# A change to a kernel

A Trainium2 kernel in raw Bass. Each change is traced through the code before it is run; then its result is given, and at the end why.

## The inputs

From the reference program:

~~~python
D_MODEL = 1024
BATCH = 1
SEQ = 512
DEPTH = 2
F32 = jnp.float32
N_MIXERS = 4
N_META = 16
EXPAND = 2
D_INNER = EXPAND * D_MODEL
RMS_EPS = 1e-6
LN_EPS = 1e-5
ROPE_THETA = 10000.0
Q_BLOCK = 128
HY_SHORT = 3
HY_EMB = 33
HY_BANDS = (HY_EMB - 1) // 2
HY_HIDDEN = 64
HY_SHORT_DECAY_PCT = 0.3
HY_LONG_DECAY_PCT = 1.5
HY_DECAY_TARGET = 1e-2
HY_FILTER_EPS = 1e-6
DA_HEAD_DIM = 64
DA_V_DIM = 2 * DA_HEAD_DIM
DA_HEADS = D_INNER // DA_V_DIM
DA_QK = DA_HEADS * 2 * DA_HEAD_DIM
DA_NORM_EPS = 1e-5
GDN_HEAD_DIM = 128
GDN_V_HEADS = D_INNER // GDN_HEAD_DIM
GDN_K_HEADS = GDN_V_HEADS // 2
GDN_QK = GDN_K_HEADS * GDN_HEAD_DIM
GDN_SHORT = 3
GDN_CHUNK = 64
CF_WIDTH = 31
N_A = (DEPTH + 3) // N_MIXERS
N_B = (DEPTH + 2) // N_MIXERS
N_C = (DEPTH + 1) // N_MIXERS
N_D = DEPTH // N_MIXERS
DEPTH_2 = 1
HEAD_DIM = 64
NEG_INF = -1e30
Q_BLOCK_2 = 64
A_HEADS = 8
IDX_HEADS = 8
IDX_DIM = 32
DSA_TOPK_MAX = 256
B_HEADS = 8
B_KV_HEADS = 2
B_GROUP = B_HEADS // B_KV_HEADS
CMP_LEN = 32
def setup_inputs(seed=0):
    out = dict(first_inputs(seed))
    for name, value in second_inputs(seed + 1).items():
        if name != "x":
            out[name + "_2"] = value
    return out
def setup_inputs(seed=0):
    import zlib
    import numpy as np
    out = dict(_drawn_inputs(seed))
    spreads = {}
    factors = {'hy_f_b1': 8.0,
     'hy_f_b2': 6.544,
     'hy_f_b3': 5.294,
     'hy_f_freq': 6.596,
     'da_subln': 3.635,
     'norm_mix_2': 4.785,
     'pe_k_2': 8.0,
     'w1_k_2': 2.672,
     'w2_k_2': 2.895,
     'pe_v_2': 3.696,
     'norm_ffn_2': 2.826,
     'b_group_2': 5.207,
     'b_expert_2': 6.355,
     'norm_final_2': 2.825}
    for name, (base, spread) in spreads.items():
        noise = np.random.default_rng([zlib.crc32(name.encode()), seed]).standard_normal(out[name].shape)
        drawn = base * np.exp(spread * noise) if base else spread * noise
        out[name] = jnp.asarray(drawn.astype(out[name].dtype))
    for name, factor in factors.items():
        out[name] = (out[name] * factor).astype(out[name].dtype)
    return out
~~~

## The kernel

This version passes the check below. Parts that the changes do not touch are left out, as marked.

~~~python
import math
import numpy as np
import concourse.bass as bass
from concourse import mybir
from contextlib import ExitStack
F32 = mybir.dt.float32
F32R = mybir.dt.float32r
I32 = mybir.dt.int32
U32 = mybir.dt.uint32
ALU = mybir.AluOpType
ACT = mybir.ActivationFunctionType
AX = mybir.AxisListType
T = 528
# ... lines 14 to 22 left out
NP, NX = 24, 16
# ... lines 24 to 28 left out
class Signals:
    def __init__(self):
        self.handles, self.counts, self.table = {}, {}, {}
    def mark(self, name, *event):
        return self.step(name, event, 1)
    def land(self, name, *event):
        return self.step(name, event, 16)
    def step(self, name, event, by):
        self.counts[name] = self.counts.get(name, 0) + by
        self.table[name, event] = self.counts[name]
        return self.handles.get(name), by
    def reached(self, name, event):
        if self.handles:
            return self.table[name, event]
        return self.table.get((name, event), 0)
# ... lines 44 to 46 left out
    def wait_ge(self, name, *event):
        self.until(name, self.signals.reached(name, event))
# ... lines 49 to 55 left out
    def then_inc(self, handle, by):
        return self
# ... lines 58 to 67 left out
def hi_part(e, hi, src, scale=1.0):
    return e.activation(hi, src, ACT.Copy, bias=0.0, scale=scale)
def lo_part(e, lo, src, hi):
    return e.tensor_tensor(lo, src, hi.bitcast(F32), ALU.subtract)
# ... lines 72 to 90 left out
def build(nc, stack, I, C, out):
    S = Signals()
    mark, land = S.mark, S.land
# ... lines 94 to 98 left out
    def plan(name, *aps):
        first[name] = len(chunks)
        for ap in aps:
# ... lines 102 to 104 left out
            chunks.append(ap)
# ... lines 106 to 169 left out
    NR, NS = 3, 2
    RING = BASE
    raw = [sb(f"wraw{i}", [128, 2048], F32, RING + 8192 * i) for i in range(NR)]
    whi = [sb(f"whi{i}", [128, 2048], F32R, RING + 8192 * (NR + i)) for i in range(NS)]
    wlo = [sb(f"wlo{i}", [128, 2048], F32R, RING + 8192 * (NR + NS + i)) for i in range(NS)]
    upcoming = {}
# ... lines 176 to 179 left out
    def lo_by(i):
        pool = i % 3 == 0 and i != DAO + 1
        if i == first["w1", "v"]:
            pool = False
        elif first["gate", "a", 2] < i <= first["gate", "b", 3] + 1:
            pool = False
        elif first["vgw"] <= i < first["cmp"]:
            pool = i in (first["ki"], first["ka"]) or i > first["gate", "a", 0]
        return ("w.lo.pool", i) if pool else ("w.lo.vec", i)
    def raw_of(i):
        k, c, _ = chunks[i]
        x = raw[i % NR] if i < EX else ex_raw[(i - EX) % ER]
        return x[:, 0:k * c]
    def landing(i):
        if i < EX:
            return f"w.raw{i % NR}"
        return f"w.gather{(i - EX) % ER}" if gathered(i) else f"w.expert{(i - EX) % ER}"
    DAO = first["dao", 0]
    ASIDE = (first["da", 0, 1], first["da", 0, 2], DAO + 2, first["vgw"], first["qi"], first["ki"], first["ka"])
    aside = []
    def split_of(i):
        k, c, _ = chunks[i]
        x = (whi[i % NS], wlo[i % NS])
        if i in ASIDE:
            x = aside[ASIDE.index(i)]
        return [y[:, 0:k * c] for y in x]
    def parts(i):
        return [y.rearrange("p (k c) -> p k c", k=chunks[i][0]) for y in split_of(i)]
    def unsplit(i):
        return raw_of(i).rearrange("p (k c) -> p k c", k=chunks[i][0])
    def each_chunk(engine, last):
        while upcoming[engine] <= min(last, len(chunks) - 1):
# ... lines 212 to 219 stand in the diff
            mix_over(w)
            if i >= EX + 14:
                w.wait_ge("ro.act", "hnt", 3)
            elif i >= EX + 12:
                w.wait_ge("hnd")
            elif i >= EX + 10:
                w.wait_ge("ro.pe", "logits")
        elif i >= NR:
            w.wait_ge(*lo_by(i - NR))
    def sync_weights(e, w, last):
        for i in each_chunk("sync", last):
# ... lines 231 to 234 left out
            dst = raw_of(i).rearrange("p (k c) -> p k c", k=k)
            for where, src in pieces:
                e.dma_start(where(dst), src).then_inc(*land(landing(i), i))
    def gather_weights(e, w, last):
        for i in each_chunk("gather", last):
# ... lines 240 to 243 left out
            dst = raw_of(i).rearrange("p (k c) -> p k c", k=k)
            e.indirect_dma_start(where(dst), None, src, bass.IndirectOffsetOnAxis(index, 0), bounds_check=src.shape[0] - 1,
                                 oob_is_err=False).then_inc(*land(landing(i), i))
    def scalar_weights(e, w, last):
        for i in each_chunk("scalar", min(last, EX - 1)):
            w.wait_ge(landing(i), i)
            if i >= NS and i not in ASIDE:
                w.wait_ge("w.done", next(x for x in range(i - NS, -1, -NS) if x not in ASIDE))
            if i == first["vgw"]:
                all_split(w)
            elif i == first["qi"]:
                w.wait_ge("w.done", DAO + 2)
            elif i == first["ki"]:
# ... lines 257 to 277 stand in the diff
    HN = at
    hn_h, hn_l = (sb(n, [128, 8, T], F32R, HN + 16896 * i) for i, n in enumerate(("hn_h", "hn_l")))
    at += 2 * 16896
    HT = at
    hT = sb("hT", [128, 8, T], F32, at)
    at += 16896
    ident = sb("ident", [128, 128], F32, at)
# ... lines 285 to 287 left out
    vec = sb("vec", [128, VECN], F32, at + 1536)
# ... lines 289 to 293 left out
    ps = stack.enter_context(nc.psum_tensor("ps", [128, 8, 512], F32))
    bank = [ps[:, i, :] for i in range(8)]
# ... lines 296 to 304 left out
    col, V, VPLACE = 0, {}, []
    for name, ap, n in VROWS:
        if col % 128 + n > 128:
            col = (col // 128 + 1) * 128
        V[name] = vec[:, col:col + n]
        VPLACE.append((ap, col // 128, col % 128, n))
# ... lines 311 to 368 left out
    def scalar_inputs(e, w):
        w.wait_ge("in.pool", "ident")
        hi_part(e, identr[:], ident[:]).then_inc(*mark("in.act", "identr"))
        w.wait_ge("in.pool", "rc")
        act(e, rc[:, 4:5], eps6, ACT.Sqrt).then_inc(*mark("in.act", "table"))
        w.wait_ge("in.act", "table")
# ... lines 375 to 384 left out
            e.tensor_copy(vec[:, 128 * b:128 * b + n], vectors_at(b)).then_inc(*mark("in.vec", "vec"))
    def vector_biases(e, w):
        ts(e, hb, V["b_in"][:, 48:64], 0.5, None, ALU.mult).then_inc(*mark("in.vec", "hb"))
        e.tensor_tensor(mb, V["conv_w1"], V["b_in"][:, 0:48], ALU.mult).then_inc(*mark("in.vec", "mb0"))
        w.wait_ge("in.vec", "mb0")
        e.tensor_tensor(mb, mb, V["conv_b"], ALU.add).then_inc(*mark("in.vec", "mb"))
# ... lines 391 to 426 left out
    def scalar_norm0(e, w):
# ... lines 428 to 432 left out
        for k in range(8):
            w.wait_ge("n0.vec", "scaled", k)
            hi_part(e, halves(hn_h[:, k, :]), scaled_in(k)).then_inc(*mark("n0.act", "hi", k))
    def vector_scaled(e, w, k):
# ... lines 437 to 445 left out
        e.scalar_tensor_tensor(scaled_in(k), halves(hT[:, k, :]), V["pre0"][:, k:k + 1], pairs[3][:, :, 0:264], ALU.mult,
                               ALU.mult).then_inc(*mark("n0.vec", "scaled", k))
    def vector_norm0(e, w):
        vector_scaled(e, w, 0)
        vector_scaled(e, w, 1)
        for k in range(8):
            w.wait_ge("n0.act", "hi", k)
            lo_part(e, halves(hn_l[:, k, :]), scaled_in(k), halves(hn_h[:, k, :])).then_inc(*mark("n0.vec", "lo", k))
# ... lines 454 to 484 left out
    for j in range(8):
        if 2 <= j <= 4:
            HY.append(("net", j - 2, len(HY)))
# ... lines 488 to 507 left out
    def tensor_hyena(e, w):
        for kind, x, step in HY:
# ... lines 510 to 526 left out
            w.wait_ge(*lo_by(n))
# ... lines 528 to 545 left out
    def scalar_hyena(e, w):
        for kind, x, step in HY:
            w.wait_ge("in.vec", "mb")
            if kind == "net":
                w.wait_ge("hy.vec", "angle", x)
                act(e, hid0[:, 0:530], fa[:], ACT.Sin).then_inc(*mark("hy.act", "net", x))
                if x == 2:
                    first_norm_over(w)
                    w.wait_ge("hy.act", "net", 2)
                    for hi, src in hdn_pieces(slice(0, 64)):
                        hi_part(e, hi, src).then_inc(*mark("hy.act", "hdn"))
# ... lines 557 to 559 left out
    def scalar_unit(e, w, x, step):
        last = first["hyo", 0] - 1
# ... lines 562 to 572 left out
        if s < 3:
# ... lines 574 to 578 left out
            act(e, halves(u[:, 1:T + 1]), src, ACT.Identity, bias=V["b_in"][:, q:q + 1]).then_inc(*mark("hy.act", "u", x))
            act(e, halves(cc[:]), src, ACT.Identity, bias=mb[:, q:q + 1],
                scale=V["conv_w1"][:, q:q + 1]).then_inc(*mark("hy.act", "evicted", x))
        else:
# ... lines 583 to 585 left out
            act(e, halves(cc[:]), src, ACT.Identity, bias=V["b_in"][:, 48 + c:49 + c]).then_inc(*mark("hy.act", "evicted", x))
# ... lines 587 to 590 left out
            e.scalar_tensor_tensor(x, y, -c, x, ALU.mult, ALU.add).then_inc(*mark("vec"))
# ... lines 592 to 597 left out
        for kind, x, step in HY:
# ... lines 599 to 614 left out
    def vector_unit(e, w, x):
        j, s, h = x
        c, q = 2 * j + h, 16 * s + 2 * j + h
        if x == (5, 1, 0):
            w.wait_ge("hy.act", "hdn")
            for (hi, src), (lo, _) in zip(hdn_pieces(slice(0, 64)), hdn_pieces(slice(64, 128))):
                lo_part(e, lo, src, hi).then_inc(*mark("hy.vec", "hdn"))
# ... lines 622 to 624 left out
        if s == 3:
            e.scalar_tensor_tensor(cc[:], th[h][:], 1.0, cc[:], ALU.add, ALU.mult).then_inc(*mark("hy.vec", "silu", x))
            w.wait_ge("hy.vec", "silu", x)
            e.scalar_tensor_tensor(gg[:, c, :], gg[:, c, :], 0.5, cc[:], ALU.mult, ALU.mult).then_inc(*mark("hy.vec", "done", x))
# ... lines 629 to 637 left out
    def gpsimd_hyena(e, w):
        last = first["hyo", 0] - 1
# ... lines 640 to 642 left out
        for kind, x, step in HY:
# ... lines 644 to 647 left out
            if x == (6, 0, 0):
                w.wait_ge("hy.act", "net", 2)
                first_norm_over(w)
                for y, part in zip((mats_h, mats_l), C["mats"]):
                    e.dma_start(flat(y[0][:]), part[:, 0:1064]).then_inc(*land("mats0"))
# ... lines 653 to 657 left out
    def sync_hyena(e, w):
        last = first["hyo", 0] - 1
# ... lines 660 to 932 left out
        hi, lo, src = (flh[i], fll[i], fsum[i][:]) if i < 2 else (flx[0:9], flx[0:9], fsum[i][0:9])
        w.wait_ge("cv.act", "fl", c, i)
        lo_part(e, lo[:], src, hi[:]).then_inc(*mark("cv.vec", "fl", c, i))
    def tensor_freq(e, w, c, z, part):
# ... lines 937 to 954 left out
        for slot in range(2):
# ... lines 956 to 959 left out
            for t, ((tiles, left_), kind) in enumerate(terms):
# ... lines 961 to 964 left out
                last = e.matmul(out, lhsT=left_, rhs=x[:, kind, :], start=False, stop=t == len(terms) - 1)
# ... lines 966 to 1040 left out
    def scalar_out(e, w, c, h):
        w.wait_ge("cv.vec" if c == 7 else "cv.pool", "y", c, h)
        hi_part(e, yh[:, 2 * c + h, :], gg[:, 2 * c + h, :]).then_inc(*mark("cv.act", "y", c, h))
# ... lines 1044 to 1054 left out
    def vector_skip(e, w, c, h):
# ... lines 1056 to 1058 left out
        e.scalar_tensor_tensor(v, v, V["skip"][:, ch:ch + 1], y_of(c, h), ALU.mult, ALU.add).then_inc(*mark("cv.vec", "skip", c, h))
# ... lines 1060 to 1067 left out
    def gpsimd_out(e, w, c, h):
# ... lines 1069 to 1071 left out
        lo_part(e, yl[:, ch, :], g, yh[:, ch, :]).then_inc(*mark("cv.pool", "yl", c, h))
# ... lines 1073 to 1198 left out
    def gpsimd_head(e, w):
        w.wait_ge(*lo_by(HEAD - 1))
# ... lines 1201 to 1203 left out
    def gpsimd_conv(e, w):
        w.wait_ge("hy.pool", "vv", (7, 2, 1))
        w.wait_ge("hy.vec", "done", (7, 2, 1))
        w.wait_ge(*lo_by(HEAD - 2))
# ... lines 1208 to 1213 left out
        w.wait_ge(*lo_by(HEAD))
# ... lines 1215 to 1218 left out
        for i in range(1, 3):
            for y, part in zip((mats_h, mats_l), C["mats"]):
                e.dma_start(flat(y[1][:, 2 * i - 2:2 * i]), part[:, 1064 * i:1064 * i + 1064]).then_inc(*land(f"mats{i}"))
# ... lines 1222 to 1255 left out
    A = FREE
# ... lines 1257 to 1279 left out
    def sync_hyo(e, w):
# ... lines 1281 to 1285 left out
        w.wait_ge(*lo_by(first["hyo", 5]))
        w.wait_ge(*lo_by(first["hyo", 7]))
        e.dma_start(cs_t[:], C["rope"][0]).then_inc(*land("rope"))
        e.dma_start(sn_t[:], C["rope"][1]).then_inc(*land("rope"))
        sync_weights(e, w, first["da", 1, 0] + 1)
    def tensor_hyo(e, w):
# ... lines 1292 to 1295 left out
        for m in range(8):
# ... lines 1297 to 1300 left out
            w.wait_ge(*lo_by(n))
# ... lines 1302 to 1331 left out
    def scalar_hyo(e, w):
        scalar_weights(e, w, first["hyo", 1])
        conv_over(w)
        for m in range(8):
# ... lines 1336 to 1340 left out
            if m == 6:
                w.wait_ge("in.pool", "eps")
                act(e, stat[:, 40:41], eps6, ACT.Sqrt).then_inc(*mark("hyo.act", "table"))
# ... lines 1344 to 1346 left out
    def vector_tile(e, w, m, i):
# ... lines 1348 to 1353 left out
        ts(e, oT[:, m, c], out_half(m, i), V["post0"][:, m:m + 1], None, ALU.mult).then_inc(*mark("hyo.vec", "evicted", m, i))
# ... lines 1355 to 1358 left out
    def vector_hyo(e, w):
        conv_over(w)
        for m in range(8):
# ... lines 1362 to 1368 left out
            if m == 3:
# ... lines 1370 to 1373 left out
                ts(e, stat[:, 3:4], V["subln"], 0.5 * (1.0 - LAM_INIT), None, ALU.mult).then_inc(*mark("hyo.vec", "lam1"))
# ... lines 1375 to 1381 left out
    def vector_low(e, w, z, k):
        c = slice(*HALF[z])
        w.wait_ge("n1.act", "hi", z, k)
        e.scalar_tensor_tensor(hn_l[:, k, c], hT[:, k, c], V["pre1"][:, k:k + 1], hn_h[:, k, c].bitcast(F32), ALU.mult,
# ... lines 1386 to 1399 left out
    def scalar_step(e, w, z, k):
        c = slice(*HALF[z])
        w.wait_ge("n1.vec", "h", z, k)
        hi_part(e, hn_h[:, k, c], hT[:, k, c], V["pre1"][:, k:k + 1]).then_inc(*mark("n1.act", "hi", z, k))
        w.wait_ge("w.done", first["hyo", 7])
        act(e, sq8[:, k, c], hT[:, k, c], ACT.Square).then_inc(*mark("n1.act", "sq", z, k))
    og = sb("og", [128, 16, L], F32, A)
    at = A + 32768
    qk_h, qk_l, vt_h, vt_l, zb = [], [], [], [], []
    for i in range(2):
        qk_h.append(sb(f"qk_h{i}", [128, L + T], F32R, at))
        qk_l.append(sb(f"qk_l{i}", [128, L + T], F32R, at + 4160))
        vt_h.append(sb(f"vt_h{i}", [128, 5, 128], F32R, at + 8320))
        vt_l.append(sb(f"vt_l{i}", [128, 5, 128], F32R, at + 10880))
        zb.append(sb(f"zb{i}", [128, L], F32, at + 13440))
# ... lines 1415 to 1426 left out
    at += 2112 + 1024
    assert at <= TOP
    spare = [RING + 8192 * i + 4096 for i in range(7)]
    cs_t, sn_t, qr0, qs0, p1a, p1b, ov = (sb(f"sp{i}", [128, T], F32, s) for i, s in enumerate(spare))
    p1 = [p1a, p1b]
    sc = [ps[:, 2 + 2 * m:4 + 2 * m, :] for m in range(2)]
# ... lines 1433 to 1441 stand in the diff
    values = ov[:, 16:T].rearrange("p (j d) -> p j d", j=4)
    QR, QS = (qr0, qr1), (qs0, qs1)
    def on(engines, *x):
        return ("on", engines, *x)
    DA = [("unit", 0, s, i) for s in range(3) for i in range(2)]
    DA += [("unit", 0, 3, 0), ("norm", 0), ("unit", 0, 3, 1), ("plain", 0, 0), ("plain", 0, 1), ("z", 0, 3, 0), ("rotated", 0, 0), ("silu", 0, 0), ("z", 0, 3, 1),
           ("rotated", 0, 1), ("silu", 0, 1), ("v16", 0), ("turn_v", 0), ("low_v", 0)]
    for h in range(15):
        for i in range(4):
            if i == 1 and h:
                DA.append(("pv", h - 1))
            if h < 15:
                DA.append(("unit", h + 1, i, 0))
# ... lines 1455 to 1468 stand in the diff
                DA.append(("unit", h + 1, i, 1))
            DA.append(("weigh", h, i))
            if i == 3 and h < 15:
# ... lines 1472 to 1478 stand in the diff
                DA.append(("rotated", h + 1, i - 1))
    def of(kind, *heads):
# ... lines 1481 to 1497 stand in the diff
    da_turn = {x: n for n, x in enumerate(x for x in DA_OF["T"] if x[0] in ("turn_v", "turn_p", "normal"))}
    da_turn_at = list(da_turn)
    def unit_free(w, h, s, i):
        if h or s:
            h, s = (h, s - 1) if s else (h - 1, 3)
            w.wait_ge("da.vec" if s == 3 else "da.act", "unit", h, s, i)
    def turn_free(w, x):
        if da_turn[x]:
            was, *of = da_turn_at[da_turn[x] - 1]
            w.wait_ge("da.vec", {"turn_v": "v0", "turn_p": "pT", "normal": "normal"}[was], *of)
# ... lines 1508 to 1511 left out
    def sync_da(e, w):
        for kind, h, *of in DA_OF["S"]:
            if kind != "unit":
# ... lines 1515 to 1517 left out
            if s < 2 and i == 1:
                width = unit_at(s, i)[0]
                w.wait_ge("da.act", "unit", h, s, 1)
                if h:
                    w.wait_ge("da.vec", "turned", h - 1, s)
# ... lines 1523 to 1526 left out
    def tensor_first(e, w, s, i, k):
# ... lines 1528 to 1530 left out
        w.wait_ge(*lo_by(n))
        w.wait_ge("n1.vec", "lo", i, k)
        t = mm3(e, first_bank(s, i)[:, 0:half], (wh[:, k, :], wl[:, k, :]), (hn_h[:, k, a:a + half], hn_l[:, k, a:a + half]), k == 0, k == 7)
        if k == 7:
            t.then_inc(*(mark("w.done", n) if i else mark("da.pe", "unit", 0, s)))
# ... lines 1536 to 1558 left out
    def tensor_da(e, w):
        tensor_first_head(e, w)
        for x in DA_OF["T"]:
# ... lines 1562 to 1565 left out
            elif kind == "unit" and (h or of[0] == 3):
# ... lines 1567 to 1571 left out
                w.wait_ge(*lo_by(n))
# ... lines 1573 to 1580 left out
                else:
                    t.then_inc(*mark("da.pe", "unit", h, s))
            elif kind == "v16":
                w.wait_ge("da.act", "unit", h, 2, 1)
# ... lines 1585 to 1588 left out
            elif kind == "turn_v":
                w.wait_ge("da.act", "unit", h, 2, 1)
# ... lines 1591 to 1596 left out
            elif kind == "scores":
                i, = of
                w.wait_ge("da.vec", "qk", h, 0)
                w.wait_ge("da.vec", "qk", h, 1)
# ... lines 1601 to 1603 left out
                qk = (qk_h[b], qk_l[b])
                for y in range(2):
                    ks = slice(L + 264 * y, L + 264 * y + 264)
                    for l, r in ((0, 0), (0, 1), (1, 0)):
                        for m in range(2):
                            c = slice(64 * m, 64 * m + 64)
                            t = e.matmul(sc[m][:, y, 0:264], lhsT=qk[l][c, q], rhs=qk[r][c, ks], start=(l + r == 0), stop=(l == 1))
                            if y and l:
                                t.then_inc(*mark("da.pe", "scores", h, i, m))
            elif kind == "turn_p":
# ... lines 1614 to 1625 left out
                e.transpose(mbank[0:16, c], p[:, 0:16], ident[:]).then_inc(*mark("da.pe", "p16", h, i))
            elif kind == "pv":
# ... lines 1628 to 1635 left out
                t.then_inc(*mark("da.pe", "pv", h))
            elif kind == "mean_sq":
                w.wait_ge("da.act", "sq", h)
                for j in range(4):
                    t = e.matmul(mbank[:, 384 + j:385 + j], lhsT=sq[b][:, 128 * j:128 * j + 128], rhs=ones[:, 0:1], start=True, stop=True)
                t.then_inc(*mark("da.pe", "ms", h))
# ... lines 1642 to 1647 stand in the diff
            elif kind == "part":
                tensor_part(e, w, of[0], h)
    def dao_bank(m):
        return bank[m % 6]
    def tensor_part(e, w, m, k):
        n = first["dao", m]
# ... lines 1654 to 1665 stand in the diff
            t.then_inc(*mark("w.done", n))
    def tensor_normal(e, w, h, b):
        w.wait_ge("da.vec", "rms", h // 4)
        for j in range(4):
            t = e.matmul(b[:, 128 * j:128 * j + 128], lhsT=ms[:, 4 * h + j:4 * h + j + 1].broadcast_to([128, 128]), rhs=ident[:], start=True, stop=True)
        t.then_inc(*mark("da.pe", "normal", h))
    def vector_normal(e, w, h, b):
        w.wait_ge("da.pe", "normal", h)
        w.wait_ge("da.vec", "og", h)
        e.tensor_tensor(og[:, h, :], og[:, h, :], b, ALU.mult).then_inc(*mark("da.vec", "normal", h))
    def scalar_first(e, w, s, i):
# ... lines 1677 to 1680 left out
        else:
            w.wait_ge("da.pe", "unit", 0, s)
        act(e, (QR[0], QR[1], ov)[s][:, sl], first_bank(s, i)[:, 0:half], ACT.Copy,
            scale=0.125 if s == 0 else 1.0).then_inc(*mark("da.act", "unit", 0, s, i))
    def scalar_first_head(e, w):
# ... lines 1686 to 1700 left out
            scalar_first(e, w, s, 1)
        scalar_weights(e, w, first["da", 1, 0])
        w.wait_ge("n1.pe", "sum")
        act(e, rt2, bank[6][:, 304:309], ACT.Sqrt, bias=eps6, scale=1.0 / D).then_inc(*mark("n1.act", "sqrt"))
        act(e, stat[:, 41:42], eps6, ACT.Exp).then_inc(*mark("n1.act", "table"))
        for z in range(2):
# ... lines 1707 to 1712 stand in the diff
            b = h % 2
            if kind == "z" or kind == "unit" and h:
                s, i = of
                n = first["da", h, s]
                width, half, a = unit_at(s, i)
                sl = slice(half * i, half * i + half)
                src = pbank[i][:, 0:half]
                scalar_weights(e, w, min(n + 1, first["dao", 0] - 1))
                if s == 3:
                    w.wait_ge("da.vec", "unit", h, s, i)
                elif i:
                    w.wait_ge("w.done", n)
                else:
                    w.wait_ge("da.pe", "unit", h, s)
                if s < 2:
                    if h:
                        w.wait_ge("da.vec", "qk", h - 1, s)
                    act(e, QR[s][:, sl], src, ACT.Copy, scale=0.125 if s == 0 else 1.0).then_inc(*mark("da.act", "unit", h, s, i))
                elif s == 2:
# ... lines 1732 to 1734 left out
                    act(e, ov[:, sl], src, ACT.Copy).then_inc(*mark("da.act", "unit", h, s, i))
                else:
                    if h or i:
                        w.wait_ge("da.vec", "silu", *((h, 0) if i else (h - 1, 1)))
                    act(e, tz[:], zb[b][:, sl], ACT.Tanh, scale=0.5).then_inc(*mark("da.act", "unit", h, s, i))
            elif kind == "rotated":
# ... lines 1741 to 1743 left out
                w.wait_ge("da.vec", "turned", h, s)
                if h >= 2:
                    w.wait_ge("da.pe", "scores", h - 2, 3, 1)
                hi_part(e, qk_h[b][:, d], QR[s][:, 0:width]).then_inc(*mark("da.act", "qk", h, s))
            elif kind == "turn_v":
                w.wait_ge("da.vec", "v0", h)
                if h >= 2:
                    w.wait_ge("da.pe", "pv", h - 2)
                hi_part(e, vt_h[b][:, 0:4, :], values).then_inc(*mark("da.act", "v", h))
            elif kind == "v16":
# ... lines 1754 to 1756 left out
                if h >= 2:
                    w.wait_ge("da.pe", "pv", h - 2)
                hi_part(e, vM[b][0:16], mbank[0:16, 384:512], rt2[0:16, 0:1]).then_inc(*mark("da.act", "v16", h))
            elif kind == "scores":
# ... lines 1761 to 1768 left out
            elif kind == "weigh":
# ... lines 1770 to 1774 left out
            elif kind == "turn_p":
# ... lines 1776 to 1778 left out
                if h:
                    w.wait_ge("da.pe", "pv", h - 1)
                hi_part(e, pT_h[:, :, c], tbank.rearrange("p (j q) -> p j q", j=4)).then_inc(*mark("da.act", "pT", h, i))
                if i == 3:
                    w.wait_ge("da.pe", "p16", h, 3)
                    if h == 0:
                        w.wait_ge("da.pool", "gaps")
                    hi_part(e, pM[0:16], mbank[0:16, :]).then_inc(*mark("da.act", "pM", h))
            elif kind == "pv":
                w.wait_ge("da.pe", "pv", h)
                act(e, og[:, h, :], mbank, ACT.Copy).then_inc(*mark("da.act", "og", h))
                if h >= 2:
                    w.wait_ge("da.pe", "ms", h - 2)
# ... lines 1792 to 1797 stand in the diff
                w.wait_ge("da.vec", "normal", h)
                w.wait_ge("w.done", DAO - 1)
                hi_part(e, ogh[:, h, :], og[:, h, :]).then_inc(*mark("dao.act", "hi", h))
            elif kind == "mean_sq" and h % 4 == 3:
                c = ms[:, 4 * h - 12:4 * h + 4]
                w.wait_ge("da.vec", "ms", h)
                act(e, c, c, ACT.Sqrt, bias=eps5, scale=1.0 / 128).then_inc(*mark("da.act", "rms", h // 4))
    def vector_da(e, w):
# ... lines 1806 to 1822 left out
        for kind, h, *of in DA_OF["V"]:
            b = h % 2
            if kind == "z" or kind == "unit" and h:
# ... lines 1826 to 1828 left out
                if s == 3:
# ... lines 1830 to 1832 left out
                    else:
                        w.wait_ge("da.pe", "unit", h, s)
                    w.wait_ge("n1.act", "r", 0)
                    w.wait_ge("n1.act", "r", 1)
                    e.tensor_tensor(zb[b][:, sl], pbank[i][:, 0:256], rrb[:, 16 + 256 * i:272 + 256 * i], ALU.mult).then_inc(*mark("da.vec", "unit", h, s, i))
            elif kind == "silu":
                i, = of
                sl = slice(256 * i, 256 * i + 256)
                w.wait_ge("da.act", "unit", h, 3, i)
                e.scalar_tensor_tensor(zb[b][:, sl], tz[:], 1.0, zb[b][:, sl], ALU.add, ALU.mult).then_inc(*mark("da.vec", "silu", h, i))
            elif kind == "plain":
                s, = of
                width = L if s == 0 else T
                w.wait_ge("da.pool", "rope", h, s)
                e.tensor_tensor(QR[s][:, 0:width], QR[s][:, 0:width], QS[s][:, 0:width], ALU.add).then_inc(*mark("da.vec", "first", s))
            elif kind == "rotated":
# ... lines 1849 to 1851 left out
                w.wait_ge("da.pool", "rope", h, s)
                if h == 0:
# ... lines 1854 to 1856 left out
                    e.tensor_tensor(QR[s][:, 0:width], QR[s][:, 0:width], rrb[:, T - width:T], ALU.mult).then_inc(*mark("da.vec", "turned", h, s))
                else:
                    e.tensor_tensor(QR[s][:, 0:width], QR[s][:, 0:width], QS[s][:, 0:width], ALU.add).then_inc(*mark("da.vec", "turned", h, s))
                w.wait_ge("da.act", "qk", h, s)
                lo_part(e, qk_l[b][:, d], QR[s][:, 0:width], qk_h[b][:, d]).then_inc(*mark("da.vec", "qk", h, s))
# ... lines 1862 to 1865 left out
            elif kind == "low_v":
                w.wait_ge("da.act", "v", h)
                lo_part(e, vt_l[b][:, 0:4, :], values, vt_h[b][:, 0:4, :]).then_inc(*mark("da.vec", "v", h))
                if h == 0 and s == 1:
                    for t in (cs_t, sn_t):
                        e.tensor_tensor(t[:], t[:], rrb[:], ALU.mult).then_inc(*mark("n1.vec", "rope"))
# ... lines 1872 to 1875 left out
            elif kind == "scores":
# ... lines 1877 to 1880 left out
                if h or i >= 2:
                    w.wait_ge("da.pe", "p16", *((h, i - 2) if i >= 2 else (h - 1, i + 2)))
                for m in range(2):
                    w.wait_ge("da.pe", "scores", h, i, m)
                    e.tensor_reduce(mx[:, m:m + 1], sc[m][:, :, 0:264], AX.XY, ALU.max, negate=True).then_inc(*mark("da.vec", "max", h, i, m))
            elif kind == "weigh":
# ... lines 1887 to 1893 left out
            elif kind == "weighed":
# ... lines 1895 to 1899 left out
            elif kind == "turn_p":
# ... lines 1901 to 1903 left out
                lo_part(e, pT_l[:, :, c], tbank.rearrange("p (j q) -> p j q", j=4), pT_h[:, :, c]).then_inc(*mark("da.vec", "pT", h, i))
                if i == 3:
                    w.wait_ge("da.act", "pM", h)
                    lo_part(e, pM[32:48], mbank[0:16, :], pM[0:16]).then_inc(*mark("da.vec", "pM", h))
            elif kind == "pv":
                w.wait_ge("da.act", "og", h)
                w.wait_ge("da.vec", "silu", h, 1)
# ... lines 1911 to 1916 stand in the diff
                    w.wait_ge("da.act", "rms", h // 4)
                    e.reciprocal(c, c).then_inc(*mark("da.vec", "rms", h // 4))
            elif kind == "normal":
                vector_normal(e, w, h, tbank)
            elif kind == "last":
# ... lines 1922 to 1932 stand in the diff
                    w.wait_ge("da.pe", "pv", 15)
                w.wait_ge("dao.act", "hi", h)
                lo_part(e, ogl[:, h, :], og[:, h, :], ogh[:, h, :]).then_inc(*mark("dao.vec", "lo", h))
    def gpsimd_da(e, w):
        w.wait_ge("n1.act", "r", 0)
        for x in (*vM, pM[:]):
            e.memset(x.bitcast(F32), 0.0).then_inc(*mark("da.pool", "gaps"))
        w.own("da.pool")
        for kind, h, *of in DA_OF["G"]:
# ... lines 1942 to 1947 left out
            elif kind == "turn_p" and of[0] == 3:
# ... lines 1949 to 1953 left out
            if kind == "unit":
                s, i = of
                lo_weights(e, w, "pool", min(first["da", h, s] + 1, first["dao", 0] - 1))
                if s < 2 and i == 1:
                    width = unit_at(s, i)[0]
                    c = slice(T - width, T)
                    w.wait_ge("rope")
                    if h:
                        w.wait_ge("n1.vec", "rope")
                    w.wait_ge(f"swap{s}", h)
                    e.tensor_tensor(QR[s][:, 0:width], QR[s][:, 0:width], cs_t[:, c], ALU.mult).then_inc(*mark("da.pool", "rope", h, s))
                    e.tensor_tensor(QS[s][:, 0:width], QS[s][:, 0:width], sn_t[:, c], ALU.mult).then_inc(*mark("da.pool", "rope", h, s))
# ... lines 1966 to 1972 left out
    aside.append([sb("aside3h", [128, 768], F32R, A + 92160), sb("aside3l", [128, 768], F32R, A + 29184)])
    aside.append(aside[2])
    aside.append([sb(f"aside4{x}", [128, 1024], F32R, A + 83968 + 4096 * j) for j, x in enumerate("hl")])
    swaps = sb("swaps", [128, 2, 128], F32, A + 24576 + 3392)
    aside.append([sb("aside5h", [128, 1024], F32R, A + 61952), sb("aside5l", [128, 1024], F32R, A + 40960)])
# ... lines 1978 to 2006 left out
    def tensor_dao(e, w):
# ... lines 2008 to 2012 left out
        w.wait_ge(*lo_by(n))
# ... lines 2014 to 2038 left out
    def scalar_dao(e, w):
        all_split(w)
        for m in range(8):
            scalar_weights(e, w, weights_beside(m))
            if m == 5:
                act(e, st2[:, 8:9], eps6, ACT.Sqrt).then_inc(*mark("dao.act", "table"))
# ... lines 2045 to 2049 left out
    def vector_dao_tile(e, w, m, i=None):
# ... lines 2051 to 2056 left out
        ts(e, oT2[:, m, c], dao_out(m, i), V["post1"][:, m:m + 1], None, ALU.mult).then_inc(*mark("dao.vec", "evicted", *tile(m, i)))
# ... lines 2058 to 2067 left out
                e.tensor_copy(pf[:], pi[:]).then_inc(*mark("vec"))
# ... lines 2069 to 2089 left out
    def gpsimd_dao(e, w):
# ... lines 2091 to 2099 left out
        for m in range(8):
            lo_weights(e, w, "pool", weights_beside(m))
            if m in (1, 3):
                w.wait_ge("dao.act", "sin", m)
                ts(e, tabs[:, m, :], tabs[:, m, :], frq[:, m:m + 1], None, ALU.mult).then_inc(*mark("dao.pool", "table", m))
    def tables_there(w):
        w.wait_ge("dao.act", "sin", 2)
        w.wait_ge("dao.pool", "table", 1)
        w.wait_ge("dao.pool", "table", 3)
# ... lines 2109 to 2128 left out
    assert B + 51200 <= TOP
# ... lines 2130 to 2179 left out
    def left(w, x):
        if x == 0:
            w.wait_ge("px.act", "left", 0)
        elif x < 9:
            w.wait_ge("px.vec", "turned", PX[x][2])
# ... lines 2185 to 2196 left out
    def tensor_project_part(e, w, x, k, z=None):
# ... lines 2198 to 2201 left out
        w.wait_ge(*lo_by(n))
# ... lines 2203 to 2241 left out
    def vector_parts(e, w, rot):
        x = rotated_at[rot]
        hi, lo, tab, scale, _ = ROT[rot]
# ... lines 2245 to 2247 left out
        else:
            w.wait_ge("n2.vec", "table", tab + 1)
# ... lines 2250 to 2261 left out
    def scalar_project(e, w, x):
# ... lines 2263 to 2268 left out
        elif x > 9 and rot is not None and ROT[rot][4]:
            left(w, x)
            hi_part(e, ROT[rot][4][0], turning(rot)[0][:]).then_inc(*mark("px.act", "plain", rot))
    def scalar_rotated(e, w, rot):
# ... lines 2273 to 2280 left out
        hi_part(e, ROT[rot][0], src).then_inc(*mark("px.act", "turned", rot))
# ... lines 2282 to 2311 left out
    def vector_project(e, w, x):
# ... lines 2313 to 2323 left out
        elif x in values_at:
            e.tensor_tensor(vraw[x][:], b, rr2[:], ALU.mult).then_inc(*mark("px.vec", "left", x))
        else:
            r = turning(rot)[0]
            if rot >= 10:
                w.wait_ge("px.vec", "turned", rot - 2)
# ... lines 2330 to 2335 left out
        hi, lo = ROT[rot][0:2]
# ... lines 2337 to 2536 left out
                    e.scalar_tensor_tensor(tabs_r[:, t, :], tabs[:, t, :], 1.0, rr2[:], ALU.mult, ALU.mult).then_inc(*mark("n2.vec", "table", t))
# ... lines 2538 to 2634 left out
    def quarter(x, m):
        return x[:, 512 * m:512 * m + 512]
# ... lines 2637 to 2745 left out
    def weighed(w, n, r):
# ... lines 2747 to 2775 left out
        to, of = place_of(n, 0)
# ... lines 2777 to 2780 left out
        to, of = place_of(n, 1)
        w.wait_ge("at.pe", "turned", n, 1)
        place_free(w, n)
        e.tensor_copy(to, of).then_inc(*mark("at.vec", "turned", n))
# ... lines 2785 to 3428 left out
    def vector_router(e, w):
# ... lines 3430 to 3485 left out
        earlier, up_to = scan[1][:, 15:47], scan[1][:, 16:48]
# ... lines 3487 to 3526 left out
        table = bank[6][:, 0:2 * NP]
# ... lines 3528 to 3607 left out
        e.scalar_tensor_tensor(s, s, 1.0, b[:, 0:256], ALU.add, ALU.mult).then_inc(*mark("mo.vec", "silu", n))
# ... lines 3609 to 3825 left out
        upcoming.update(sync=0, gather=0, scalar=0, vec=0, pool=0, choose=0)
    begin()
    for engine in (sync, scalar, vector, gpsimd, tensor):
        engine(Dry(), Waits(Dry(), S))
    for name in S.counts:
        S.handles[name] = stack.enter_context(nc.semaphore("s_" + name.replace(".", "_")))
# ... lines 3832 to 3854 left out
    lo, hi = math.log(1e-2) / 1.5, math.log(1e-2) / 0.3
    deltas = np.abs(np.linspace(lo, hi, E, dtype=np.float32))
    decay = np.exp(-t * deltas[None, :]).astype(np.float32)
    both = np.zeros((2, 265, E), np.float32)
    both[0] = decay[0:265]
# ... lines 3860 to 3939 left out
    arrays, I, C = {}, {}, {}
# ... lines 3941 to 3943 left out
        I[name] = nc.dram_tensor("in_" + name, a.shape, mybir.dt.from_np(a.dtype), kind="ExternalInput").ap()
# ... lines 3945 to 3952 left out
~~~

## The check

Each version is built for the chip and then run in the instruction-level simulator with its race detector on. The run must end, and the outputs must be finite and agree with the reference within bounds. A version can fail by a data race, a semaphore race, a deadlock, NaN or inf, wrong values, a read of memory that it has not written, or a refusal by the build. The simulator fills memory that was never written with NaN and refuses most reads of bytes that still belong to an earlier tile.

## Change 1, to the kernel above

~~~diff
--- before.py
+++ after.py
@@ -212,8 +212,10 @@
             upcoming[engine] += 1
             yield upcoming[engine] - 1
     def raw_free(w, i):
-        if DAO <= i < DAO + NR:
-            rotations_over(w)
+        if i == DAO:
+            w.wait_ge("da.vec", "qk", 15, 0)
+        elif DAO < i < DAO + NR:
+            w.wait_ge("da.pool", "rope", 15, 1)
         if i >= EX + ER:
             w.wait_ge("w.done", i - ER)
         elif i >= EX + NR:
@@ -257,21 +259,13 @@
                 w.wait_ge("dao.act", "sin", 3)
             elif i == first["ka"]:
                 w.wait_ge("w.done", DAO + 7)
-            if i == DAO:
-                rotations_over(w)
-            elif i == DAO + 1:
-                w.wait_ge("da.vec", "p", 14, 2)
-            elif i == DAO + 2:
+            if i == DAO + 2:
                 w.wait_ge("da.pe", "pv", 15)
             hi_part(e, split_of(i)[0], raw_of(i)).then_inc(*mark("w.hi", i))
     def lo_weights(e, w, engine, last):
         for i in each_chunk(engine, min(last, EX - 1)):
             if lo_by(i)[0] == f"w.lo.{engine}":
                 w.wait_ge("w.hi", i)
-                if i == DAO:
-                    w.wait_ge("da.vec", "p", 14, 3)
-                elif i == DAO + 1:
-                    w.wait_ge("da.vec", "v", 15)
                 hi, lo = split_of(i)
                 lo_part(e, lo, raw_of(i), hi).then_inc(*mark(*lo_by(i)))
     at = RING + 8192 * 7
@@ -1433,9 +1427,7 @@
     tbank, mbank, pbank = bank[6], bank[7], [bank[0], bank[1]]
     def p1_of(h, i):
         return p1[i % 2] if h < 15 else (qr1, qs1)[i % 2]
-    def rotations_over(w):
-        w.wait_ge("da.vec", "qk", 15, 0)
-        w.wait_ge("da.vec", "qk", 15, 1)
+    assert DAO % NR == 2 and DAO % NS == 0
     aside.append([sb(f"aside2{x}", [128, 2048], F32R, A + 67584 + 8192 * j) for j, x in enumerate("hl")])
     ogh = sb("ogh", [128, 16, L], F32R, HN)
     ogl = sb("ogl", [128, 16, L], F32R, A + 32768)
@@ -1455,14 +1447,14 @@
             if i:
                 DA.append(("turn_p", h, i - 1))
             elif h:
-                DA.append(on("AG", "turn_p", h - 1, 3))
+                DA.append(("turn_p", h - 1, 3))
             if i == 2 and h:
                 DA.append(("mean_sq", h - 1))
             if i == 3 and h < 15:
                 DA.append(("v16", h + 1))
+            if i == 3 and h == 14:
+                DA += [("hi_q", DAO, 0), ("hi_q", DAO, 1)]
             DA.append(("scores", h, i))
-            if i == 0 and h:
-                DA.append(on("TV", "turn_p", h - 1, 3))
             if i == 3 and h < 15:
                 DA.append(("silu", h + 1, 0))
             if h < 15:
@@ -1472,7 +1464,7 @@
                 DA.append(("turn_v", h + 1))
             DA.append(("weighed", h, i))
             if i == 3 and h < 15:
-                DA += [("low_v", h + 1), ("silu", h + 1, 1)]
+                DA += [("low_v", h + 1), ("silu", h + 1, 1)] if h < 14 else [("lo_q", DAO, 0), ("lo_q", DAO, 1)]
             if i == 2 and h > 4:
                 DA.append(("normal", h - 5))
             if i in (1, 2) and h < 15:
@@ -1481,17 +1473,23 @@
         return [(kind, h) for h in heads]
     def parts_of(*heads):
         return [("part", k, m) for k in heads for m in range(2)]
-    DA += [("hi_w", DAO), ("turn_p", 14, 3), ("scores", 15, 0), ("lo_w", DAO), ("weigh", 15, 0), *of("og_hi", 0, 1), ("hi_w", DAO + 1), ("weighed", 15, 0),
-           *of("og_lo", 0, 1)]
-    DA += [("pv", 14), ("turn_p", 15, 0), ("scores", 15, 1), ("part", 0, 0), ("part", 1, 0), ("lo_w", DAO + 1), ("weigh", 15, 1), *of("og_hi", 2, 3, 4),
-           ("weighed", 15, 1), *of("og_lo", 2, 3)]
-    DA += [("turn_p", 15, 1), ("mean_sq", 14), ("scores", 15, 2), ("part", 0, 1), ("part", 1, 1), *parts_of(2, 3), *of("og_lo", 4), ("weigh", 15, 2),
-           *of("og_hi", 5, 6), ("weighed", 15, 2), *of("og_lo", 5, 6), ("normal", 10), ("normal", 11)]
-    DA += [("turn_p", 15, 2), ("scores", 15, 3), *parts_of(4, 5, 6), ("weigh", 15, 3), ("table", 15), *of("og_hi", 7, 8), ("weighed", 15, 3),
-           *of("og_lo", 7, 8)]
-    DA += [("turn_p", 15, 3), *of("og_hi", 9, 10, 11), *of("og_lo", 9, 10), *parts_of(7), ("pv", 15), *parts_of(8), *of("og_lo", 11), ("mean_sq", 15),
-           ("hi_w", DAO + 2), *parts_of(9, 10), ("last", 12), ("last", 13), ("og_hi", 12), ("og_lo", 12), *parts_of(11), ("last", 14), ("og_hi", 13), ("og_lo", 13),
-           ("last", 15), ("og_hi", 14), ("og_lo", 14), ("og_hi", 15), ("og_lo", 15), ("lo_w", DAO + 2), *parts_of(12, 13, 14, 15)]
+    def quarters(kind, n, *m):
+        return [(kind, n, x) for x in m]
+    DA += [("scores", 15, 0), on("V", "weigh", 15, 0), ("turn_p", 14, 3), on("A", "weigh", 15, 0), on("T", "beside", 10),
+           *quarters("hi_q", DAO + 1, 0), *of("og_hi", 0), ("weighed", 15, 0)]
+    DA += [("scores", 15, 1), on("V", "beside", 10), ("weigh", 15, 1), *of("og_lo", 0), ("weighed", 15, 1), on("TA", "pv", 14)]
+    DA += [("turn_p", 15, 0), ("scores", 15, 2), *of("og_hi", 1), *of("og_lo", 1), on("V", "weigh", 15, 2), ("turn_p", 15, 1), on("A", "weigh", 15, 2),
+           on("T", "beside", 11), *of("og_hi", 2, 3), ("weighed", 15, 2)]
+    DA += [("scores", 15, 3), ("part", 0, 0), ("part", 1, 0), on("T", "mean_sq", 14), on("T", "turn_p", 15, 2), on("V", "beside", 11),
+           *quarters("lo_q", DAO + 1, 0), *of("og_lo", 2), on("V", "weigh", 15, 3), on("VAG", "turn_p", 15, 2), on("V", "mean_sq", 14), on("A", "weigh", 15, 3),
+           on("A", "table", 15), *of("og_hi", 4), ("part", 0, 1), ("part", 1, 1), *parts_of(2), *of("og_lo", 3), ("weighed", 15, 3), ("silu", 15, 1), ("low_v", 15)]
+    DA += [("turn_p", 15, 3), *parts_of(3), *of("og_hi", 5, 6), *quarters("hi_q", DAO + 1, 1), *quarters("hi_q", DAO, 2), on("V", "pv", 14), *of("og_lo", 4),
+           *quarters("lo_q", DAO + 1, 1), *of("og_lo", 5), ("pv", 15), *of("og_hi", 7, 8), *quarters("hi_q", DAO + 1, 2, 3),
+           *quarters("hi_q", DAO, 3), *of("og_hi", 9, 10, 11), *parts_of(4, 5), on("T", "mean_sq", 15), *of("og_lo", 6), on("V", "mean_sq", 15),
+           *of("og_lo", 7), on("A", "mean_sq", 15), *quarters("lo_q", DAO, 2), *quarters("lo_q", DAO + 1, 2), *of("og_lo", 8), ("hi_w", DAO + 2), *parts_of(6, 7, 8),
+           ("last", 12), ("last", 13), *of("og_lo", 9, 10, 11), *quarters("lo_q", DAO, 3), *quarters("lo_q", DAO + 1, 3), ("og_hi", 12), ("og_lo", 12),
+           *parts_of(9, 10), ("last", 14), ("og_hi", 13), ("og_lo", 13), ("last", 15), ("og_hi", 14), ("og_lo", 14), ("og_hi", 15), ("og_lo", 15),
+           ("lo_w", DAO + 2), *parts_of(11, 12, 13, 14, 15)]
     def order_of(engine):
         return [x[2:] if x[0] == "on" else x for x in DA if x[0] != "on" or engine in x[1]]
     DA_OF = {engine: order_of(engine) for engine in "TVAGS"}
@@ -1642,6 +1640,9 @@
             elif kind == "normal":
                 turn_free(w, x)
                 tensor_normal(e, w, h, tbank)
+            elif kind == "beside":
+                w.wait_ge("da.vec", "unit", 15, 3, h % 2)
+                tensor_normal(e, w, h, bank[h % 2])
             elif kind == "last":
                 w.wait_ge("da.act", "exp", 15, 3, 1)
                 tensor_normal(e, w, h, bank[2 + h % 4])
@@ -1654,12 +1655,12 @@
         wh, wl = parts(n)
         if k == 0:
             if m < 2:
-                w.wait_ge("da.vec", "unit", 15, 3, m)
+                w.wait_ge("da.vec", "normal", 10 + m)
             elif m < 6:
                 w.wait_ge("da.vec", "normal", 12 + (m + 2) % 4)
             else:
                 w.wait_ge("dao.vec", "evicted", m - 6)
-        w.wait_ge(*lo_by(n))
+        w.wait_ge(*(("w.lo.vec", n, k // 4) if m < 2 and k < 12 else lo_by(n)))
         w.wait_ge("dao.vec", "lo", k)
         t = mm3(e, dao_bank(m), (wh[:, k, :], wl[:, k, :]), (ogh[:, k, :], ogl[:, k, :]), k == 0, k == 15)
         if k == 15:
@@ -1707,6 +1708,28 @@
             a, b = HALF[z]
             w.wait_ge("n1.pe", "r", z)
             act(e, rrb[:, a:b], bank[7 - z][:, 0:b - a], ACT.Copy).then_inc(*mark("n1.act", "r", z))
+    def scalar_split(e, w, n, m):
+        if m == 0:
+            assert upcoming["scalar"] == n
+            upcoming["scalar"] += 1
+            w.wait_ge(landing(n), n)
+            w.wait_ge("w.done", n - NS)
+        elif m == 2 and n == DAO:
+            w.wait_ge("da.vec", "turned", 15, 0)
+        elif m == 2:
+            w.wait_ge("da.vec", "p", 14, 2)
+        hi_part(e, quarter(split_of(n)[0], m), quarter(raw_of(n), m)).then_inc(*mark("w.hi", n, m))
+    def vector_split(e, w, n, m):
+        if m == 0:
+            assert upcoming["vec"] == n
+            upcoming["vec"] += 1
+        elif m == 2 and n == DAO:
+            w.wait_ge("da.vec", "p", 14, 3)
+        elif m == 2:
+            w.wait_ge("da.vec", "v", 15)
+        w.wait_ge("w.hi", n, m)
+        hi, lo = split_of(n)
+        lo_part(e, quarter(lo, m), quarter(raw_of(n), m), quarter(hi, m)).then_inc(*(mark("w.lo.vec", n, m) if m < 3 else mark(*lo_by(n))))
     def scalar_da(e, w):
         scalar_first_head(e, w)
         for kind, h, *of in DA_OF["A"]:
@@ -1792,6 +1815,8 @@
                 act(e, sq[b][:, 0:L], mbank, ACT.Square).then_inc(*mark("da.act", "sq", h))
             elif kind == "hi_w":
                 scalar_weights(e, w, h)
+            elif kind == "hi_q":
+                scalar_split(e, w, h, *of)
             elif kind == "table":
                 act(e, stat[:, 40:41], eps6, ACT.Sqrt).then_inc(*mark("da.act", "table"))
             elif kind == "og_hi":
@@ -1911,6 +1936,8 @@
                 e.scalar_tensor_tensor(og[:, h, :], og[:, h, :], stat[:, 3:4], zb[b][:], ALU.mult, ALU.mult).then_inc(*mark("da.vec", "og", h))
             elif kind == "mean_sq":
                 w.wait_ge("da.pe", "ms", h)
+                if h == 14:
+                    w.wait_ge("da.pe", "p16", 15, 2)
                 e.tensor_copy(ms[:, 4 * h:4 * h + 4], mbank[:, 384:388]).then_inc(*mark("da.vec", "ms", h))
                 if h % 4 == 3:
                     c = ms[:, 4 * h - 12:4 * h + 4]
@@ -1922,11 +1949,16 @@
                 vector_normal(e, w, h, bank[2 + h % 4])
             elif kind == "lo_w":
                 lo_weights(e, w, "vec", h)
+            elif kind == "lo_q":
+                vector_split(e, w, h, *of)
+            elif kind == "beside":
+                vector_normal(e, w, h, bank[h % 2])
             elif kind == "og_lo":
                 if h < 4:
                     w.wait_ge("da.pe", "scores", 14, 3, 1)
                 elif h < 7:
                     w.wait_ge("da.pe", "pv", 14)
+                    w.wait_ge("da.vec", "og", 14)
                 elif h < 11:
                     w.wait_ge("da.pe", "scores", 15, 3, 1)
                 else:
~~~

### Trace

1. The hunks in order.
 - `raw_free`: DAO waits `qk 15 0`; DAO+1 and DAO+2 wait `rope 15 1`.
 - `scalar_weights` and `lo_weights` lose their DAO and DAO+1 special waits.
 - `rotations_over` goes and an assert on DAO comes.
 - DA loop: `turn_p h-1 3` moves before `scores h 0` on T and V. `hi_q` DAO 0,1 and `lo_q` DAO 0,1 are added, and `silu 15 1` and `low_v 15` move out.
 - DA tail: rewritten with `beside`, quarters and per-engine orders.
 - Tensor: `beside` on bank 0/1, and `tensor_part` waits per quarter.
 - New `scalar_split` and `vector_split`, with their dispatch.
 - V `mean_sq 14` waits `p16 15 2`; `og_lo` 4..6 wait `og 14`.

2. Ring bytes. Spare i starts at RING+8192*i+4096 and is 2112 bytes long, so it covers quarter 2 of slot i and the first 64 bytes of quarter 3. Slots 0..6 are raw0, raw1, raw2, whi0, whi1, wlo0, wlo1, with cs_t, sn_t, qr0, qs0, p1a, p1b, ov above. The assert gives DAO raw2, whi0, wlo0, and DAO+1 raw0, whi1, wlo1. The constants of the old code agree: `i != DAO + 1` in `lo_by` fits (DAO+1)%3 == 0.

3. Does the DAO load overwrite live qr0? The last reader is the `lo_part` marked `qk 15 0`, itself behind `w.wait_ge("da.act", "qk", h, s)`. The new wait covers both. DAO+1 covers cs_t and DAO+2 covers sn_t; Pool reads both before the second `rope 15 1` increment, which is the recorded count. Lower halves keep `lo_by(i - NR)`. Closed.

4. Quarter writes.
 - whi0 q2 (qs0): last read is `turned 15 0`, waited for.
 - whi1 q2 (p1a): `p 14 2`.
 - wlo0 q2 (p1b): `p 14 3`.
 - wlo1 q2 (ov): `v 15`, the low_v read.
 - q3 follows q2 on the same engine after the same wait, so the 64-byte tail is covered.
 - q0 waits `w.done n-NS`: DAO-2 is da 15,2, completed by unit 15,2,1 at h=14, i=2, before `hi_q` at i=3. DAO-1 completes in unit 15,3,1.
 - V is ordered by `w.hi n m`, so the old lo tile has been read.

5. Are the cursors right? At unit 15,2, `scalar_weights(min(n + 1, DAO - 1))` brings scalar to DAO, so `assert upcoming["scalar"] == n` holds at `hi_q` DAO,0. DAO+1,0 comes next on both engines, and `hi_w` DAO+2 finds DAO+2. The V unit lines are left out, but `lo_q` follows unit 15,3,1. Neither chunk is Pool's, by `lo_by`. `quarter` is a later def in the same function, bound before the engines run.

6. Semaphore targets. `w.lo.vec` is raised by V alone in program order: DAO 0,1; DAO+1 0,1; DAO 2; DAO+1 2; DAO 3; DAO+1 3. Part k reads columns 128k..128k+127, inside quarter k//4. k=0 waits quarter 0, k=8 quarter 2, k=12..15 `lo_by`, which is marked at m=3. The DAO+3 load waits the m=3 count of DAO too. Sound.

7. `beside`: head 10 goes to bank 0 after `unit 15 3 0`, the zb eviction from pbank[0]; head 11 to bank 1 after `unit 15 3 1`. Then `part 0 m` waits `normal 10+m`, which V increments after reading. The PE write never meets V's read in a bank. `rms 2` comes from mean_sq 11, long before.

8. Bank 7 in the tail. PE order: turn_p 14,3; pv 14; turn_p 15,0; turn_p 15,1; mean_sq 14; turn_p 15,2; turn_p 15,3; pv 15; mean_sq 15. Formerly V's copy of ms came before p 15,2, which held back p16 15,2. Now V copies later: can p16 15,2 collide with the read? The new `w.wait_ge("da.pe", "p16", 15, 2)` puts the read after it. p16 15,3 writes columns 384..511 over ms; PE needs p 15,3, which V makes in `weighed 15 3` after mean_sq 14 if `p` is marked there. The Trainium skill's PSUM page makes two engines in one bank and quadrant an error, so this matters. The marking lines are left out; the name and the V-before-A `weigh` order fit `weighed`.

9. Could that wait deadlock? PE turn_p 15,2 needs p 15,2 and, by `turn_free`, pT 15,1, both earlier on V. An explicit PE wait for ms 14 would close a cycle; the PE turn_p lines are left out. V's `turn_p 15 2` also precedes mean_sq 14 and already needs the tbank transposes of PE turn_p 15,2, and the loop order gives ms before p(h,2) without an explicit wait. Nothing printed forms a cycle.

10. Late `pv 14` on V. It reads zb[0] at A+46208..48256. ogl 6 covers A+45056..47104 and ogl 7 the next 2048 bytes. `og_lo` 4 waits `og 14` and V issues pv 14 before it, so 6 and 7 are behind it. ogl 0..3 end at A+40960, inside qk buffers of head 14; ogl 4..6 cover vt, behind pv 14. Closed.

11. Late `silu 15 1` and `low_v 15`. tz has no later Scalar writer and ov is guarded by `v 15`. The aside2 write for DAO+2 waits pv 15. PE pv 15 consumes vt_l, whose `v 15` count comes after silu on `da.vec`; the PE wait line is left out.

12. Loop order on T and V. PE turn_p h-1,3 needs p h-1,3, already made; V then waits A's pT and pM, which A makes before scores h,0. V scores h,0 waits p16 h-1,2, earlier on PE. V scores 15,1 needs p16 14,3, 15,2 needs 15,0, 15,3 needs 15,1: each precedes the corresponding PE scores. No cycle.

13. Tail blocking. PE parts 0,0 and 1,0 need og_lo 0,1, DAO q0 and normal 10, all before V weigh 15,3. Part 0,1 needs normal 11 and DAO+1 q0, both before V's turn_p 15,2. Parts 4,5 need q1 and og_lo 4,5, before V mean_sq 15. That V step waits A's rms; A has only og_hi 7..11 and quarters ahead of it, none waiting on later V work. Last 12,13 use banks 2,3 after rms 3; parts 9,10 follow V's last 13. It drains.

14. Coverage: og_hi and og_lo each appear once for 0..15, parts 0..15 once per m, normals 10..15 once, and all eight quarter pairs once. No written value changes.

15. Weighing: the riskiest access is V's late ms 14 read in bank 7, closed by the added `p16 15 2` wait on one side and by p 15,3 on the other. Residual risk sits in the left-out waits of turn_p and pv. The printed lines forecast a pass.

Verdict before the run: it passes the check (chance of passing: 80 in 100).

### Result

The version passed the check. It also gave the right result on a Trainium2 chip.

## Why change 1 passed

A near version failed with a data race:

~~~text
PsumBankConflict: PSUM bank conflict (core 0): PE WRITE(ps) and the earlier DVE READ(ps) both use PSUM bank 7, partitions 0-31, and nothing orders them: the earlier instruction is DVE instruction #1349 and engine PE is only synchronized with DVE instructions through #1344.
Prior Instruction I-7110 : DVE TensorCopy wait:S[s_da_pe]>=390 out=[dt.float32@ms_173_set+56:[[64, 128], [1, 4]]] in=[dt.float32@ps_set+3968:[[4096, 128], [1, 4]]]  update:S[s_da_vec]++1
[cut]
~~~

From that version to this one:

~~~diff
--- before.py
+++ after.py
@@ -1482,8 +1482,8 @@
            on("T", "beside", 11), *of("og_hi", 2, 3), ("weighed", 15, 2)]
     DA += [("scores", 15, 3), ("part", 0, 0), ("part", 1, 0), on("T", "mean_sq", 14), on("T", "turn_p", 15, 2), on("V", "beside", 11),
-           *quarters("lo_q", DAO + 1, 0), on("V", "mean_sq", 14), *of("og_lo", 2), on("V", "weigh", 15, 3), on("VAG", "turn_p", 15, 2), on("A", "weigh", 15, 3),
+           *quarters("lo_q", DAO + 1, 0), *of("og_lo", 2), on("V", "weigh", 15, 3), on("VAG", "turn_p", 15, 2), on("V", "mean_sq", 14), on("A", "weigh", 15, 3),
            on("A", "table", 15), *of("og_hi", 4), ("part", 0, 1), ("part", 1, 1), *parts_of(2), *of("og_lo", 3), ("weighed", 15, 3), ("silu", 15, 1), ("low_v", 15)]
-    DA += [("turn_p", 15, 3), *parts_of(3), *of("og_hi", 5, 6), *quarters("hi_q", DAO + 1, 1), *quarters("hi_q", DAO, 2), *of("og_lo", 4),
-           *quarters("lo_q", DAO + 1, 1), *of("og_lo", 5), on("V", "pv", 14), ("pv", 15), *of("og_hi", 7, 8), *quarters("hi_q", DAO + 1, 2, 3),
+    DA += [("turn_p", 15, 3), *parts_of(3), *of("og_hi", 5, 6), *quarters("hi_q", DAO + 1, 1), *quarters("hi_q", DAO, 2), on("V", "pv", 14), *of("og_lo", 4),
+           *quarters("lo_q", DAO + 1, 1), *of("og_lo", 5), ("pv", 15), *of("og_hi", 7, 8), *quarters("hi_q", DAO + 1, 2, 3),
            *quarters("hi_q", DAO, 3), *of("og_hi", 9, 10, 11), *parts_of(4, 5), on("T", "mean_sq", 15), *of("og_lo", 6), on("V", "mean_sq", 15),
            *of("og_lo", 7), on("A", "mean_sq", 15), *quarters("lo_q", DAO, 2), *quarters("lo_q", DAO + 1, 2), *of("og_lo", 8), ("hi_w", DAO + 2), *parts_of(6, 7, 8),
@@ -1937,4 +1937,6 @@
             elif kind == "mean_sq":
                 w.wait_ge("da.pe", "ms", h)
+                if h == 14:
+                    w.wait_ge("da.pe", "p16", 15, 2)
                 e.tensor_copy(ms[:, 4 * h:4 * h + 4], mbank[:, 384:388]).then_inc(*mark("da.vec", "ms", h))
                 if h % 4 == 3:
@@ -1957,4 +1959,5 @@
                 elif h < 7:
                     w.wait_ge("da.pe", "pv", 14)
+                    w.wait_ge("da.vec", "og", 14)
                 elif h < 11:
                     w.wait_ge("da.pe", "scores", 15, 3, 1)
~~~

The easiest place to break is bank 7, which holds both the head-14 mean squares and the `p16` transposes. On the tensor queue `mean_sq 14` is followed directly by `turn_p 15 2`. Of the vector marks, its transpose into `mbank[0:16, c]` needs only earlier ones, so nothing makes it wait for the vector copy of `mbank[:, 384:388]`.

The near version had vector `mean_sq 14` before `weigh 15 3`, waiting only for `ms`. The message shows it: the TensorCopy reads at 3968 = 7·512 + 384, four columns, into `ms`, and PE is synchronized only through #1344, not #1349. The PE write is not named; the `p16 15 2` transpose is likely, since it touches partitions 0-15 of the reported quadrant.

The passing version moves the copy behind vector `turn_p 15 2` and adds `w.wait_ge("da.pe", "p16", 15, 2)`, so the read follows that write. The next `p16` write likely waits for `p 15 3`, made after the copy; that wait is left out. Before the change, the copy preceded `p 15 2`.

The deciding rule is in the message and the Trainium skill's PSUM page: two engines must be ordered per bank and quadrant, even at different columns.

The trace in hindsight. The forecast was right. Step 8 decided it: it picked the late `mbank` read, named the added `p16` wait as its guard, and used the bank-and-quadrant rule. Step 9 tested that wait for a cycle. The bank offset and the byte ranges for `zb[0]` and `ogl` recount correctly.

Steps 5, 8, 9 and 11 rested partly on left-out lines: the vector cursor, where `p` is marked, the waits in tensor `turn_p`, and the waits before tensor `pv`. The pass settles for the simulator that these neither deadlock nor race; the correct chip result agrees but does not prove ordering.

To carry over. When a per-engine reordering delays a PSUM read past later matmuls or transposes on the tensor queue, find for each later write to that bank and quadrant the wait that orders it against the read, even where the columns differ. If the read is moved after such a write, check that the write needs nothing the reader makes later.
